# A change to a kernel

A Trainium2 kernel in raw Bass. Each change is traced through the code before it is run; then its result is given, and at the end why.

## The inputs

From the reference program:

~~~python
D_MODEL = 1024
BATCH = 1
SEQ = 512
DEPTH = 2
DEC_BATCH = 8
DEC_SEQ = 1
PAST_LEN = 2048
PAGE_SIZE = 128
N_A = DEPTH // 2
N_B = DEPTH - N_A
RWKV_HEAD = 64
RWKV_H = D_MODEL // RWKV_HEAD
DECAY_LORA = 64
AAA_LORA = 64
N_MIX = 6
GN_EPS = 64e-5
MLA_H = 8
QK_NOPE = 128
QK_ROPE = 64
V_HEAD = 128
Q_LORA = 384
KV_LORA = 256
ROPE_THETA = 10000.0
ATTN_SCALE = (QK_NOPE + QK_ROPE) ** -0.5
Q_BLOCK = 128
EPS = 1e-6
kernel_name = "yoco_rwkv7_mla_step"
_drawn_inputs = setup_inputs
def setup_inputs(seed: int = 0) -> dict:
    key = jax.random.key(seed)
    ks = iter(jax.random.split(key, 64))
    def nrm(shape, scale=1.0):
        return jax.random.normal(next(ks), shape, jnp.float32) * scale
    D = D_MODEL
    n_pages = PAST_LEN // PAGE_SIZE
    n_used = DEC_BATCH * n_pages
    n_phys = n_used + n_used // 4
    page_table = jax.random.permutation(next(ks), n_phys)[:n_used].reshape(DEC_BATCH, n_pages).astype(jnp.int32)
    H, K = RWKV_H, RWKV_HEAD
    return {
        "x_prompt": nrm((BATCH, SEQ, D)),
        "x_sample": nrm((DEC_BATCH, DEC_SEQ, D)),
        "c_prompt": nrm((BATCH, D)),
        "c_sample": nrm((DEC_BATCH, D)),
        "state_wkv": nrm((N_A, DEC_BATCH, H, K, K), 0.3),
        "state_shift": nrm((N_A, DEC_BATCH, D)),
        "cache_kv_latent": nrm((n_phys, PAGE_SIZE, KV_LORA)),
        "cache_k_rope": nrm((n_phys, PAGE_SIZE, QK_ROPE)),
        "page_table": page_table,
        "ada_w": nrm((DEPTH, D, 3 * D), 0.5 * D ** -0.5),
        "ada_b": nrm((DEPTH, 3 * D), 0.02),
        "norm_pre": 1.0 + nrm((DEPTH, D), 0.02),
        "norm_post": 1.0 + nrm((DEPTH, D), 0.02),
        "a_mu": jax.random.uniform(next(ks), (N_A, N_MIX, D), jnp.float32),
        "a_w_in": nrm((N_A, 4, D, D), D ** -0.5),
        "a_w0": -2.0 + nrm((N_A, D), 0.5),
        "a_w1": nrm((N_A, D, DECAY_LORA), D ** -0.5),
        "a_w2": nrm((N_A, DECAY_LORA, D), 0.5 * DECAY_LORA ** -0.5),
        "a_a0": nrm((N_A, D), 0.3),
        "a_a1": nrm((N_A, D, AAA_LORA), D ** -0.5),
        "a_a2": nrm((N_A, AAA_LORA, D), 0.5 * AAA_LORA ** -0.5),
        "a_k_k": 0.85 + nrm((N_A, D), 0.02),
        "a_k_a": 1.0 + nrm((N_A, D), 0.02),
        "a_r_k": nrm((N_A, H, K), 0.1),
        "a_gn_w": 1.0 + nrm((N_A, D), 0.02),
        "a_gn_b": nrm((N_A, D), 0.02),
        "a_w_out": nrm((N_A, D, D), D ** -0.5),
        "kv_ada_w": nrm((D, 2 * D), 0.5 * D ** -0.5),
        "kv_ada_b": nrm((2 * D,), 0.02),
        "kv_norm": 1.0 + nrm((D,), 0.02),
        "kv_w_a": nrm((D, KV_LORA + QK_ROPE), D ** -0.5),
        "kv_a_norm": 1.0 + nrm((KV_LORA,), 0.02),
        "kv_w_b": nrm((KV_LORA, MLA_H, QK_NOPE + V_HEAD), KV_LORA ** -0.5),
        "b_w_in": nrm((N_B, D, Q_LORA + MLA_H * V_HEAD), D ** -0.5),
        "b_q_norm": 1.0 + nrm((N_B, Q_LORA), 0.02),
        "b_w_q": nrm((N_B, Q_LORA, MLA_H, QK_NOPE + QK_ROPE), Q_LORA ** -0.5),
        "b_w_out": nrm((N_B, MLA_H * V_HEAD, D), (MLA_H * V_HEAD) ** -0.5),
    }
def setup_inputs(seed=0):
    import zlib
    import numpy as np
    out = dict(_drawn_inputs(seed))
    spreads = {}
    factors = {'norm_post': 4.63, 'a_gn_w': 6.062, 'a_gn_b': 6.429, 'kv_norm': 3.155, 'b_q_norm': 6.515}
    for name, (base, spread) in spreads.items():
        noise = np.random.default_rng([zlib.crc32(name.encode()), seed]).standard_normal(out[name].shape)
        drawn = base * np.exp(spread * noise) if base else spread * noise
        out[name] = __import__('jax').numpy.asarray(drawn.astype(out[name].dtype))
    for name, factor in factors.items():
        out[name] = (out[name] * factor).astype(out[name].dtype)
    return out
~~~

## The kernel

This version passes the check below. Parts that the changes do not touch are left out, as marked.

~~~python
from contextlib import ExitStack
import numpy as np
import concourse.bass as bass
from concourse import mybir
F32 = mybir.dt.float32
I32 = mybir.dt.int32
ALU = mybir.AluOpType
ACT = mybir.ActivationFunctionType
AX_X = mybir.AxisListType.X
P = 128
D = 1024
KT = D // P
T = 512
NS = 8
N = T + NS
HALF = N // 2
HD = 64
PAIRS = D // P
# ... lines 19 to 27 left out
H = 8
# ... lines 29 to 38 left out
PAST = NPAGES * PAGE
NEG = -1e30
(V_PRE0, V_PRE1, V_POST0, V_POST1, V_MU, V_W0, V_A0, V_KK, V_KA, V_RK, V_GNW, V_GNB, V_KVN) = (
    0, 1, 2, 3, 4, 10, 11, 12, 13, 14, 15, 16, 17)
NVEC = 18
ADA_COLS = 512
ADA_GROUPS = 8 * D // ADA_COLS
ADA_MT = ADA_COLS // P
# ... lines 47 to 52 stand in the diff
def build(nc, d, o):
    ctx = ExitStack()
    with ctx:
        def sb(name, shape, dt=F32):
            return ctx.enter_context(nc.sbuf_tensor(name, shape, dt))
        def sem(name):
            return ctx.enter_context(nc.semaphore(name))
        ring = sb("ring", [P, 3, 4096])
# ... lines 61 to 65 left out
        ident = sb("ident", [P, P])
        ones = sb("ones", [P, P])
        cT = sb("cT", [P, KT, 1 + NS])
        adab = sb("adab", [P, MOD_TILES])
        mod = sb("mod", [P, MOD_TILES, 1 + NS])
        A0 = sb("A0", [P, KT, 1 + NS])
        decbuf = sb("decbuf", [P, 8, PAIRS, NS])
# ... lines 73 to 82 left out
        cutX = cutter(ring[:, 2, :], 4096)
# ... lines 84 to 98 left out
        S = cutA(P)
# ... lines 100 to 119 left out
        lora1 = ring[:, 2, 0:KT * P].rearrange("p (k e) -> p k e", k=KT)
        shin = ring[:, 2, KT * P:KT * P + KT * NS].rearrange("p (k n) -> p k n", k=KT)
        shout = ring[:, 2, 1200:1200 + KT * (1 + NS)].rearrange("p (k n) -> p k n", k=KT)
        pj = ctx.enter_context(nc.psum_tensor("pj", [P, 2, 2, 512], F32))
        bk = ctx.enter_context(nc.psum_tensor("bk", [P, 4, 512], F32))
        pjs = [pj[:, s, :, 0:HALF] for s in range(2)]
        def two(ap):
            return ap.rearrange("p (a n) -> p a n", a=2)
        Sd = XM[:, 0, :, :].rearrange("p k n -> p (k n)")[:, 0:HD * HD].rearrange("p (i j) -> p i j", i=HD)
        Wd1 = XM[:, 1, :, :].rearrange("p k n -> p (k n)")[:, 0:HD * HD].rearrange("p (i j) -> p i j", i=HD)
        Wd2 = XM[:, 2, :, :].rearrange("p k n -> p (k n)")[:, 0:HD * HD].rearrange("p (i j) -> p i j", i=HD)
        cut0b = cutter(R2[:, :, :].rearrange("p a b -> p (a b)"), KT * N)
        dturn = cut0b(6 * P).rearrange("p (q j) -> p q j", q=6)
        dq = cut0b(6 * HD).rearrange("p (q j) -> p q j", q=6)
        sa = cut0b(HD)
        yd = cut0b(HD)
        bst, bag, rsd = cut0b(6), cut0b(2), cut0b(1)
        ydt = cut0b(P)
# ... lines 138 to 175 left out
        CKg = [R1g[:, 0:4096], ring[:, 0, :], ring[:, 1, :]]
        CRg = [ring[:, 2, i * 1024:(i + 1) * 1024] for i in range(3)]
# ... lines 178 to 180 left out
        KC = [x.rearrange("p (a k) -> p a k", a=2) for x in (ring[:, 2, 3072:4096], qag[:, 0:1024])]
        KR = [decbuf[:, :, :, :].rearrange("p a b c -> p (a b c)")[0:ROPE], qag[0:ROPE, 1024:1536]]
        WO = [ring[:, 1, :], R1g[:, 0:4096]]
        ptab = sb("ptab", [P, NS], I32)
        pidx = sb("pidx", [P, NS], I32)
        prow = sb("prow", [P, 1])
        s_const = sem("constants_loaded")
# ... lines 188 to 193 stand in the diff
        s_ss = sem("square_sums_done")
        s_ms = sem("mean_squares_ready")
        s_rstd = sem("rstd_ready")
        s_xm = sem("mixed_input_ready")
        s_l1 = sem("lora1_loaded")
        s_hid = sem("lora_hidden_products")
        s_hida = sem("lora_hidden_by_act")
# ... lines 201 to 205 left out
        s_pjm = sem("projection_slot_filled")
# ... lines 207 to 232 left out
        s_adb = sem("later_ada_tiles_stored")
# ... lines 234 to 241 left out
        s_ydm = sem("decode_y_moved")
        s_ydt = sem("decode_y_turned")
# ... lines 244 to 282 left out
        s_ds = sem("decode_scores_done")
        s_dsd = sem("decode_softmax_by_dve")
        s_dsp = sem("decode_max_all_partitions")
        s_dsa = sem("decode_exp_done")
        s_dn = sem("decode_sums_done")
        s_dv = sem("decode_values_done")
        s_dvd = sem("decode_latent_ready")
        s_qpd = sem("decode_q_rope_moved")
# ... lines 291 to 300 stand in the diff
            return 5 * (n // TT) + n % TT + 1
        def used(n):
            name, g = stream[n]
            if name == "ada":
                return s_wu, n + 1
            return {"w_out": (s_om, 4 * g + 4), "kv_w_a": (s_kvm, 5), "b_w_in": (s_bm, QT + 4 * g),
                    "w_q": (s_bm, B_K if g else B_PE), "uk": (s_bm, B_L + 1)}[name]
        block = ctx.enter_context(nc.Block())
        def counter(eng, own):
            count = {}
            def mark(ins, s=None):
                s = own if s is None else s
                count[id(s)] = count.get(id(s), 0) + 1
                ins.then_inc(s, 1)
                return s, count[id(s)]
            def then(ins, s=None):
                eng.wait_ge(*mark(ins, s))
            return then, mark
        def store_state(sp, m):
            sp.wait_ge(s_Soa, m + 1)
            for h in range(2):
                sp.dma_start(o["wkv_p"][2 * m + h], Sout[h * HD:(h + 1) * HD, h * HD:(h + 1) * HD]).then_inc(s_Sst, 16)
        @block.sync
        def _(sp):
            for name, dst in (("ident", ident[:, :]), ("ones", ones[:, :]), ("vecs", vecs[:, :, :]),
# ... lines 326 to 346 stand in the diff
            sp.dma_start(R0[:, :, :], d["xT"]).then_inc(s_xr, 16)
            sp.dma_start(Sd, d["Sd"]).then_inc(s_sd, 16)
            for n, (name, g) in enumerate(stream):
                if n >= 3:
                    sp.wait_ge(*used(n - 3))
                src = d[name][g]
                sp.dma_start(ring[:, n % 3, 0:src.shape[1]], src).then_inc(s_w[n % 3], 16)
            sp.wait_ge(s_kvn, 5)
            for n in range(NS):
                if n >= 1:
                    sp.wait_ge(s_dv, n)
                sp.dma_start(ckr[0:1, :], kvn[n:n + 1, TT, 0:KVL]).then_inc(s_ckr, 16)
                if n >= NS - 2:
                    i = n - (NS - 2)
                    sp.dma_start(WO[i], d["b_w_out"][i]).then_inc(s_bw[i], 16)
            sp.wait_ge(s_res, 2)
            sp.dma_start(o["y"], R0[:, :, :]).then_inc(s_y, 16)
            sp.wait_ge(s_y, 16)
            sp.wait_ge(s_Sst, 32 * PAIRS)
            sp.wait_ge(s_store, 16)
            sp.wait_ge(s_dso, 16)
            sp.wait_ge(s_kvo, 160)
        @block.scalar
        def _(act):
# ... lines 371 to 391 left out
            def prep(m, part):
                v = m % 2
                if part == "r":
                    act.wait_ge(s_pjm, NUSE * m + U_R + 1)
# ... lines 396 to 401 left out
                if part == "k":
                    act.wait_ge(s_pjm, NUSE * m + U_K + 1)
                    mark(A(two(kT), pjs[1], ACT.Identity))
                    mark(A(two(sqk), pjs[1], ACT.Square, scale=vecs[:, V_KK, m:m + 1]), s_ra)
                if part == "v":
                    act.wait_ge(s_pjm, NUSE * m + U_V + 1)
                    mark(A(two(vT), pjs[0], ACT.Identity), s_ra)
                if part == "g":
                    act.wait_ge(s_pjm, NUSE * m + U_G + 1)
# ... lines 411 to 413 left out
                if part == "wa":
                    act.wait_ge(s_pjm, NUSE * m + U_W + 1)
# ... lines 416 to 418 left out
                    act.wait_ge(s_pjm, NUSE * m + U_A + 1)
# ... lines 420 to 431 left out
                if part == "tv":
                    act.wait_ge(s_pjm, NUSE * m + U_TV + 1)
                    act.wait_ge(s_zero, 1)
                    mark(A(Vx[v].rearrange("p c (h x) -> p c h x", x=HD)[:, :, 0:3:2, :],
                           pj[:, 0, 0, :].rearrange("p (c h x) -> p c h x", c=TT, h=2), ACT.Identity), s_ra)
                if part == "tb":
                    act.wait_ge(s_pjm, NUSE * m + U_TB + 1)
                    mark(A(BK[v].rearrange("p a c j -> p a (c j)"), pj[:, 1, :, :], ACT.Identity), s_ra)
            def scan(m, ch):
                pr = slice((ch % 2) * C, (ch % 2) * C + C)
                n = 4 * (NCH * m + ch)
                act.wait_ge(s_sc, n + 1)
                if ch == 0 and m >= 1:
# ... lines 445 to 447 left out
                mark(A(SAx[pr].rearrange("p (h x) -> p h x", x=HD)[:, 0:3:2, :],
                       bk[pr, 0, 0:P].rearrange("p (h x) -> p h x", h=2), ACT.Identity), s_sce)
            def norm(m):
# ... lines 451 to 457 left out
                then(A(ysq, bk[:, 1, :], ACT.Ln, scale=1.0 / HD, bias=GN_EPS))
# ... lines 459 to 461 left out
            for m in range(PAIRS):
                more = m + 1 < PAIRS
                if more:
                    for part in ("r", "k", "v", "g", "wa"):
                        prep(m + 1, part)
                for ch in range(NCH):
                    scan(m, ch)
                    if more and ch == 1:
                        prep(m + 1, "kk")
                    if more and ch == 2:
                        prep(m + 1, "cum")
                    if more and ch == 6:
                        prep(m + 1, "tv")
                norm(m)
                if more:
                    prep(m + 1, "tb")
            act.wait_ge(s_yT, PAIRS)
            act.wait_ge(s_pp, 3 * PAIRS)
            act.wait_ge(s_Sst, 32 * PAIRS)
# ... lines 481 to 484 left out
            def ada(n):
                g = stream[n][1]
                act.wait_ge(s_wu, n + 1)
                for t in range(ADA_MT):
                    mark(A(mod[:, ADA_MT * g + t, :], bk[:, n % 2, 9 * t:9 * t + 9], ACT.Identity,
                           bias=adab[:, ADA_MT * g + t:ADA_MT * g + t + 1]), s_adb)
            def turn_factors():
                act.wait_ge(s_dt, 1)
                mark(A(dturn[0:HD, 0:4, :], pj[0:HD, 0, 0, :].rearrange("p (q j) -> p q j", q=4), ACT.Identity))
                then(A(dturn[0:HD, 4:6, :], pj[0:HD, 0, 1, 0:256].rearrange("p (q j) -> p q j", q=2), ACT.Identity))
# ... lines 495 to 501 stand in the diff
            act.wait_ge(s_dd, 5)
            then(A(rsd, bag[:, 1:2], ACT.Ln, bias=GN_EPS))
            mark(A(rsd, rsd, ACT.Exp, scale=-0.5), s_dr)
# ... lines 505 to 512 stand in the diff
                    mark(A(two(SQ[:, t, :]), pjs[t % 2], ACT.Square), s_nq)
                    mark(A(two(Y[:, t, :]), pjs[t % 2], ACT.Identity), s_oa)
            nn = [0]
            def rstd(x):
                nn[0] += 1
                act.wait_ge(s_nd, nn[0])
                then(A(x, x, ACT.Ln))
# ... lines 520 to 527 left out
            for k in range(KT):
                mark(A(H1[:, k, 0:T], HN[:, k, 0:T], ACT.Identity, scale=A0[:, k, 0:1], bias=mod[:, M_SH1 + k, 0:1]), s_hha)
            for t in range(5):
                n = P if t < TT else NS
                act.wait_ge(s_kvm, t + 1)
                then(A(rtmp[0:n, 0:KVL], pj[0:n, t % 2, 0, 0:KVL], ACT.Square, accum_out=kss[0:n, 0:1]), s_kva)
# ... lines 534 to 580 left out
            def cache_turned(n):
# ... lines 582 to 584 left out
                mark(A(KC[n % 2], pj[:, 0, :, :], ACT.Identity), s_kta)
# ... lines 586 to 593 left out
                if n + 1 < NSTEP:
                    row_exp(n + 1)
                if s >= 1 and g == 1:
                    decode_exp(s - 1)
            decode_exp(NS - 1)
            out_tiles(1)
            rstd(st)
        @block.tensor
# ... lines 602 to 608 stand in the diff
                w = ring[:, g % 2, :].rearrange("p (k e) -> p k e", k=KT)
                for t in range(ADA_MT):
                    for k in range(KT):
                        last = mm(bk[:, g % 2, 9 * t:9 * t + 9], w[:, k, t * P:(t + 1) * P], cT[:, k, :],
                                  start=(k == 0), stop=(k == KT - 1))
                last.then_inc(s_ada_mm, 1)
                if g == 1:
                    pe.wait_ge(s_sq, 1)
                    for k in range(KT):
                        for a in range(2):
                            last = mm(pj[:, 0, a, 0:HALF], ones[:, :], R2[:, k, a * HALF:(a + 1) * HALF],
# ... lines 620 to 622 left out
            for e in range(2):
                pe.wait_ge(s_xm, e + 1)
                for k in range(KT):
                    for a in range(2):
                        last = mm(pj[e * LORA:(e + 1) * LORA, e, a, 0:HALF], lora1[:, k, e * LORA:(e + 1) * LORA],
                                  XM[:, e, k, a * HALF:(a + 1) * HALF], start=(k == 0), stop=(k == KT - 1))
                last.then_inc(s_hid, 1)
            def project(m, e):
                s = e % 2
                if m == 0:
                    pe.wait_ge(s_xm, (5, 6, 3, 4)[e])
                if e == U_R:
                    pe.wait_ge(s_pw[m % 2], 32 * (m // 2 + 1))
                    if m >= 1:
                        pe.wait_ge(s_ra, 7 * m - 1)
                    else:
                        pe.wait_ge(s_hida, 2)
                if e == U_K and m >= 1:
                    pe.wait_ge(s_ra, 7 * m)
                if e == U_V:
                    pe.wait_ge(s_ra, 7 * m + 1)
                if e == U_G:
                    pe.wait_ge(s_ra, 7 * m + 2)
                w = ring[:, m % 2, :].rearrange("p (e k c) -> p e k c", e=4, k=KT)
                for k in range(KT):
                    for a in range(2):
                        last = mm(pj[:, s, a, 0:HALF], w[:, e, k, :], XM[:, e, k, a * HALF:(a + 1) * HALF],
                                  start=(k == 0), stop=(k == KT - 1))
                last.then_inc(s_pjm, 1)
            def lora(m, e):
# ... lines 653 to 660 left out
                for a in range(2):
                    last = mm(pj[:, e, a, 0:HALF], lora2[r, m % 2, :], lhid[r, a * HALF:(a + 1) * HALF],
                              start=True, stop=True)
                last.then_inc(s_pjm, 1)
            def head_sums(m, which):
# ... lines 666 to 671 left out
                for a in range(2):
                    last = mm(pj[:, which, a, 0:HALF], bones, x[:, a * HALF:(a + 1) * HALF], start=True, stop=True)
                last.then_inc(s_pjm, 1)
            def turn_v(m):
                pe.wait_ge(s_rd, 3 * m + 2)
                for t in range(TT):
                    last = tr(pj[:, 0, 0, t * P:(t + 1) * P], vT[:, t * P:(t + 1) * P], ident[:, :])
                last.then_inc(s_pjm, 1)
            def turn_bk(m):
                pe.wait_ge(s_pd, 4 * m + 4)
                pe.wait_ge(s_rd, 3 * m + 3)
                for a, x in ((0, cum), (1, sqk)):
                    for t in range(TT):
                        last = tr(pj[:, 1, a, t * P:(t + 1) * P], x[:, t * P:(t + 1) * P], ident[:, :])
                last.then_inc(s_pjm, 1)
            def chunk_products(m):
# ... lines 688 to 692 left out
                for half in range(2):
                    for h in range(2):
                        r = slice(h * HD, (h + 1) * HD)
                        for u in range(4):
                            t, cp = 2 * half + u // 2, u % 2
                            ch = 2 * t + cp
                            for a, x in ((0, Bt), (1, Kt_)):
                                c0 = (u // 2) * 256 + a * P
                                last = mm(bk[cp * C:(cp + 1) * C, 2 * half + h, c0:c0 + P], x[r, ch * C:(ch + 1) * C],
                                          AR[v][r, ch, :, :].rearrange("p a t -> p (a t)"), start=True, stop=True)
                        last.then_inc(s_M, 1)
                pe.wait_ge(s_Me, 5 * m + 2)
                for h in range(2):
                    r = slice(h * HD, (h + 1) * HD)
                    for ch in range(NCH):
                        t, cp = ch // 2, ch % 2
                        last = mm(bk[cp * C:(cp + 1) * C, h, t * C:(t + 1) * C], AR[v][r, ch, 0, :],
                                  Bt[r, ch * C:(ch + 1) * C], start=True, stop=True)
# ... lines 711 to 715 left out
                        last = mm(bk[r, out, b * C:(b + 1) * C], lhsT[r, b, :], rhs_[r, b, :], start=True, stop=True)
                return last
            def level_z(m, l):
                pe.wait_ge(s_Te, (NLEV + 1) * m + l + 1)
                blocks(0, Mab, Tt).then_inc(s_Z, 1)
            def level_t(m, l):
                pe.wait_ge(s_Ze, NLEV * m + l + 1)
# ... lines 723 to 728 stand in the diff
                pr = slice(cp * C, (cp + 1) * C)
                n = NCH * m + ch
                both = lambda x: x.rearrange("p (h x) -> p h x", x=HD)[:, 0:3:2, :]
                pe.wait_ge(s_Se, n + m + 1)
                if ch == 0:
                    pe.wait_ge(s_Te, (NLEV + 1) * (m + 1))
                mm(bk[pr, 3, 0:P], AR[v][:, ch, 0, :], S, start=True, stop=False)
                for h in range(2):
# ... lines 737 to 747 stand in the diff
                y = bk[:, 2, ch * C:(ch + 1) * C]
                mm(y, S, AR[v][:, ch, 1, :], start=True, stop=False)
                for h in range(2):
                    mm(y, SAx[pr, h * HD:h * HD + P], MM[pr, h * TT + t, 1, :], start=False, stop=False)
                    last = mm(y, Vx[v][pr, t, h * HD:h * HD + P], MM[pr, h * TT + t, 3, :],
                              start=False, stop=(h == 1))
                last.then_inc(s_sc, 1)
            def norm(m):
# ... lines 756 to 758 left out
                tr(bk[:, 3, 0:P], S, ident[:, :]).then_inc(s_So, 1)
# ... lines 760 to 770 left out
            for m in range(PAIRS):
                more = m + 1 < PAIRS
                chunk_products(m)
                if more:
                    project(m + 1, 0)
                for l in range(NLEV):
                    level_z(m, l)
                    if more:
# ... lines 779 to 783 left out
                for ch in range(NCH):
                    scan(m, ch)
                    if more and ch == 0:
                        head_sums(m + 1, 0)
                    if more and ch == 4:
                        head_sums(m + 1, 1)
                    if more and ch == 5:
                        turn_v(m + 1)
                norm(m)
                if more:
                    turn_bk(m + 1)
            def arrived(n):
                pe.wait_ge(s_w[n % 3], 16 * (n // 3 + 1))
            pe.wait_ge(s_yT, PAIRS)
            pe.wait_ge(s_Soa, PAIRS)
            pe.wait_ge(s_pp, 3 * PAIRS)
            for q in range(6):
# ... lines 801 to 807 stand in the diff
                w = ring[:, n % 3, :].rearrange("p (k e) -> p k e", k=KT)
                for t in range(ADA_MT):
                    for k in range(KT):
# ... lines 811 to 819 stand in the diff
                return i
            def out_tiles(layer, src):
                for t in range(KT):
                    if layer == 0:
                        n = SI[("w_out", t // 4)]
                        arrived(n)
                        w = ring[:, n % 3, :]
                        if t == 0:
# ... lines 828 to 836 left out
                    for k in range(KT):
                        for a in range(2):
                            last = mm(pj[:, t % 2, a, 0:HALF], w[:, k, (t % 4) * P:(t % 4 + 1) * P],
# ... lines 840 to 851 left out
            n = SI[("kv_w_a", 0)]
            arrived(n)
            kw = ring[:, n % 3, 0:KT * 384].rearrange("p (k e) -> p k e", k=KT)
            pe.wait_ge(s_hh, 2)
            pe.wait_ge(s_oa, KT)
            def kv_turn(t):
# ... lines 858 to 861 left out
                for a in range(3):
                    last = tr(bk[:, 2, a * c:(a + 1) * c], kvn[0:c, t, a * P:(a + 1) * P], ident[0:c, 0:c])
                last.then_inc(s_kvt, 1)
            for t in range(5):
# ... lines 866 to 868 left out
                for k in range(KT):
                    last = mm(pj[0:c, t % 2, 0, 0:384], HK[:, k, t * P:t * P + c], kw[:, k, :],
# ... lines 871 to 877 left out
            for t in range(QT + KT):
                g = 0 if t < QT else 1 + (t - QT) // 4
                n = SI[("b_w_in", g)]
# ... lines 881 to 883 left out
                w = ring[:, n % 3, 0:KT * wid].rearrange("p (k e) -> p k e", k=KT)
# ... lines 885 to 888 left out
                for k in range(KT):
                    for a in range(2):
                        last = mm(pj[:, t % 2, a, 0:HALF], w[:, k, e * P:(e + 1) * P], H1[:, k, a * HALF:(a + 1) * HALF],
# ... lines 892 to 900 left out
            for u in range(16):
                n = SI[("w_q", u // 8)]
                arrived(n)
                w = ring[:, n % 3, 0:QT * D].rearrange("p (k e) -> p k e", k=QT)
# ... lines 905 to 914 left out
                for k in range(QT):
                    for a in range(2):
                        last = mm(pj[:, slot, a, 0:HALF], w[:, k, e * P:(e + 1) * P], qa[:, k, a * HALF:(a + 1) * HALF],
                                  start=(k == 0), stop=(k == QT - 1))
                last.then_inc(s_bm, 1)
            n = SI[("uk", 0)]
            arrived(n)
            uk = ring[:, n % 3, 0:2048].rearrange("p (a e) -> p a e", a=2)
            ukT = ring[:, n % 3, 2048:4096].rearrange("p (h c) -> p h c", h=H)
# ... lines 924 to 937 left out
            for a in range(2):
                for h in range(H):
                    c0 = (a * H + h) * NS
                    last = mm(bk[:, 2, c0:c0 + NS], ukT[:, h, a * P:(a + 1) * P], QN[:, h, T:N], start=True, stop=True)
# ... lines 942 to 950 left out
            def turn_rows(n):
                pe.wait_ge(s_sd2, n + 1)
                pe.wait_ge(s_pa1, n)
                for b in range(n % TT + 1):
                    last = tr(bk[:, 1, b * P:(b + 1) * P], PN[:, b * P:(b + 1) * P], ident[:, :])
# ... lines 956 to 964 left out
            def turn_cache(n):
# ... lines 966 to 971 left out
                for k in range(4):
                    ks = slice(k * P, (k + 1) * P)
                    for a in range(2):
                        tr(pj[:, 0, a, ks], CK[v][:, 4 * g + k, a * P:(a + 1) * P], ident[:, :])
                    last = tr(pj[0:ROPE, 1, 0, ks], CR[v][:, 4 * g + k, :], ident[:, :])
                last.then_inc(s_kt, 1)
            def cache_scores(n):
# ... lines 979 to 983 left out
                for k in range(4):
                    ks = slice(k * P, (k + 1) * P)
                    out = pj[:, 1, 1, (4 * g + k) * H:(4 * g + k + 1) * H]
# ... lines 987 to 990 left out
                if g == TT - 1:
                    out = pj[0:1, 1, 1, NPAGES * H:(NPAGES + 1) * H]
# ... lines 993 to 1032 left out
        def _(pool):
# ... lines 1034 to 1038 left out
            then(G.tensor_scalar(omka, vecs[:, V_KA, :], -1.0, 1.0, ALU.mult, ALU.add), s_zp)
            then(G.memset(SAx[:, HD:2 * HD], 0.0), s_zero)
            then(G.memset(Vx[0][:, :, HD:2 * HD], 0.0), s_zero)
            then(G.memset(Vx[1][:, :, HD:2 * HD], 0.0), s_zero)
            for m in range(PAIRS):
# ... lines 1044 to 1049 left out
                then(G.tensor_scalar(kmT, aT, col(V_KA), omka[:, m:m + 1], ALU.mult, ALU.add))
# ... lines 1051 to 1061 left out
            bi = lambda q: dq[:, q, :].unsqueeze(1).to_broadcast([P, HD, HD])
            bj = lambda x: x.unsqueeze(2).to_broadcast([P, HD, HD])
# ... lines 1064 to 1084 left out
        def _(dve):
# ... lines 1086 to 1088 left out
            def ada(g):
                dve.wait_ge(s_ada_mm, g + 1)
                mark(V.tensor_tensor(mod[:, ADA_MT * g:ADA_MT * (g + 1), :],
                                     bk[:, g % 2, 0:36].rearrange("p (t n) -> p t n", n=9),
                                     adab[:, ADA_MT * g:ADA_MT * (g + 1)].unsqueeze(2).to_broadcast([P, ADA_MT, 9]),
                                     ALU.add), s_ada_out)
            ada(0)
            ada(1)
            dve.wait_ge(s_ss, 1)
            then(V.tensor_scalar(two(stat), pjs[0], 1.0 / D, EPS, ALU.mult, ALU.add), s_ms)
# ... lines 1099 to 1107 stand in the diff
            for k in range(KT):
                mark(V.tensor_scalar(R1[:, k, 0:T], R1[:, k, 0:T], A0[:, k, 0:1], mod[:, M_SH0 + k, 0:1],
                                     ALU.mult, ALU.add))
            then(V.tensor_tensor(R1[:, :, T:N], R1[:, :, T:N], A0[:, :, 1:9], ALU.mult))
            then(V.tensor_tensor(R1[:, :, T:N], R1[:, :, T:N], mod[:, M_SH0:M_SH0 + KT, 1:9], ALU.add))
            then(V.tensor_copy(shout, R1[:, :, T - 1:N]), s_shout)
            mark(V.tensor_tensor(R2[:, :, 1:T], R1[:, :, 0:T - 1], R1[:, :, 1:T], ALU.subtract))
# ... lines 1115 to 1117 left out
            for n, (e, dst) in enumerate(((4, 0), (5, 1), (2, 2), (3, 3), (0, 0), (1, 1))):
                if n >= 4:
                    dve.wait_ge(s_hid, n - 3)
                for k in range(KT):
                    last = V.scalar_tensor_tensor(XM[:, dst, k, :], R2[:, k, :], vecs[:, V_MU + e, k:k + 1],
                                                  R1[:, k, :], ALU.mult, ALU.add)
# ... lines 1124 to 1127 left out
            then(V.tensor_scalar(lhid[0:LORA], lhid[0:LORA], -2.0, 1.0, ALU.mult, ALU.add), s_hidr)
            def chunk(x, t0=0):
                return x[:, 0:T].rearrange("p (c t) -> p c t", c=NCH)
            def prep(m, part):
                v = m % 2
                col = lambda n: vecs[:, n, m:m + 1]
                if part == "g":
                    dve.wait_ge(s_pa, 4 * m + 1)
                    if m >= 1:
                        dve.wait_ge(s_pp, 3 * m)
                        dve.wait_ge(s_pjm, NUSE * m)
                    then(V.tensor_tensor(two(gT[v]), pjs[1], two(gT[v]), ALU.mult), s_rd)
                if part == "cum":
                    dve.wait_ge(s_pa, 4 * m + 2)
                    dve.wait_ge(s_mask, 112)
                    then(V.tensor_tensor_scan(cum, scanm, sg, 0.0, ALU.mult, ALU.add))
                    then(V.tensor_tensor(cumx, cum, sg, ALU.subtract), s_pd)
                if part == "ss":
                    dve.wait_ge(s_pjm, NUSE * m + U_SS + 1)
# ... lines 1147 to 1153 left out
                if part == "bon":
                    dve.wait_ge(s_pjm, NUSE * m + U_BO + 1)
# ... lines 1156 to 1165 left out
                if part == "bh":
                    pcb = pc[:, v, :].unsqueeze(2).to_broadcast([P, NCH, C])
                    then(V.tensor_tensor(chunk(cum), chunk(Bt), pcb, ALU.mult))
                    then(V.tensor_tensor(chunk(sqk), chunk(Kt_), pcb, ALU.mult), s_pd)
            def masks(m):
                if m == 0:
                    dve.wait_ge(s_store, 16)
                for n in range(4):
                    half, h = n // 2, n % 2
                    dve.wait_ge(s_M, 5 * m + n + 1)
                    b0 = h * TT + 2 * half
                    then(V.tensor_tensor(MM[:, b0:b0 + 2, :, :].rearrange("p b q t -> p b (q t)"),
                                         bk[:, n, :].rearrange("p (b x) -> p b x", b=2),
                                         maskM.unsqueeze(1).to_broadcast([P, 2, 256]), ALU.mult), s_Me)
                dve.wait_ge(s_M, 5 * m + 5)
                then(V.tensor_tensor(Mab.rearrange("p (h b) t -> p h b t", h=2),
                                     bk[:, 0:2, 0:256].rearrange("p h (b t) -> p h b t", b=TT),
                                     lowm.unsqueeze(1).unsqueeze(1).to_broadcast([P, 2, TT, C]), ALU.mult), s_Me)
                idb = id64.unsqueeze(1).to_broadcast([P, BLK, C])
                for x, dst, a in ((MM[:, :, 0, :], Tt, 1), (Mab, Tm, 0)):
                    then(V.scalar_tensor_tensor(dst, x, -1.0, lv1[:, a, :].unsqueeze(1).to_broadcast([P, BLK, C]),
                                                ALU.mult, ALU.mult))
                    then(V.tensor_tensor(dst, dst, idb, ALU.add), s_Te if a else None)
            def level_z(m, l):
                dve.wait_ge(s_Z, NLEV * m + l + 1)
                then(V.tensor_tensor(Zt, bk[:, 0, :].rearrange("p (b t) -> p b t", b=BLK),
                                     lvm[:, l, :].unsqueeze(1).to_broadcast([P, BLK, C]), ALU.mult), s_Ze)
# ... lines 1193 to 1195 left out
                mark(V.tensor_tensor(Tt, Tt, bk[:, 2, :].rearrange("p (b t) -> p b t", b=BLK), ALU.subtract), s_Te)
                if l < NLEV - 1:
                    dve.wait_ge(s_T, n + 2)
                    mark(V.tensor_tensor(Tm, Tm, bk[:, 1, :].rearrange("p (b t) -> p b t", b=BLK), ALU.subtract))
            def scan(m, ch):
                v = m % 2
                n = 4 * (NCH * m + ch)
                dve.wait_ge(s_sc, n + 3)
# ... lines 1204 to 1209 stand in the diff
                then(V.scalar_tensor_tensor(yc, bk[:, 0, :], -1.0 / HD, yc, ALU.mult, ALU.add), s_gnd)
                dve.wait_ge(s_gna, 3 * m + 3)
                then(V.tensor_tensor(yc, yc, ysq, ALU.mult))
                then(V.tensor_scalar(yc, yc, vecs[:, V_GNW, m:m + 1], vecs[:, V_GNB, m:m + 1], ALU.mult, ALU.add))
                then(V.tensor_tensor(yc, yc, bon[v][:, 0:T], ALU.add))
                then(V.tensor_tensor(R1[:, m, 0:T], yc, gT[v][:, 0:T], ALU.mult), s_yT)
            for part in ("g", "cum", "ss", "kk", "rk", "bon", "ar", "bt", "bh"):
                prep(0, part)
            for m in range(PAIRS):
                more = m + 1 < PAIRS
# ... lines 1220 to 1223 left out
                for l in range(NLEV):
                    level_z(m, l)
                    if more and l == 3:
                        prep(m + 1, "g")
                    level_t(m, l)
                if more:
                    prep(m + 1, "cum")
                for ch in range(NCH):
# ... lines 1232 to 1237 stand in the diff
            bi = lambda q: dq[:, q, :].unsqueeze(1).to_broadcast([P, HD, HD])
            bj = lambda x: x.unsqueeze(2).to_broadcast([P, HD, HD])
            dve.wait_ge(s_pt, 16)
            dve.wait_ge(s_cb, 128)
            then(V.tensor_scalar(pidx[:, :], ptab[:, :], 8.0, prow[:, 0:1], ALU.mult, ALU.add), s_pidx)
            dve.wait_ge(s_dq, 32)
            dve.wait_ge(s_sd, 16)
            then(V.tensor_tensor(Wd1, Sd, bi(3), ALU.mult), s_dd)
            then(V.tensor_reduce(sa, Wd1, AX_X, ALU.add))
# ... lines 1247 to 1250 left out
            then(V.tensor_tensor(Sd, Sd, Wd2, ALU.add), s_dd)
            then(V.tensor_tensor(Wd1, Sd, bi(0), ALU.mult))
            then(V.tensor_reduce(yd, Wd1, AX_X, ALU.add))
# ... lines 1254 to 1257 left out
            dve.wait_ge(s_ydt, 1)
            r1d = R1[:, :, T:N]
            bc = lambda x: x.unsqueeze(2).to_broadcast([P, KT, NS])
            then(V.tensor_tensor(r1d, pj[:, 1, 0, 0:HD].rearrange("p (m s) -> p m s", m=PAIRS), bc(vecs[:, V_GNW, :]), ALU.mult))
            then(V.tensor_tensor(r1d, r1d, bc(vecs[:, V_GNB, :]), ALU.add))
            then(V.tensor_tensor(r1d, r1d, decbuf[:, 6, :, :], ALU.add))
            then(V.tensor_tensor(r1d, r1d, decbuf[:, 7, :, :], ALU.mult), s_r1)
            nn = [0]
            def mean(width):
                nn[0] += 1
                dve.wait_ge(s_ns, nn[0])
                then(V.tensor_scalar(two(st), bk[:, 2:4, 0:HALF], 1.0 / width, EPS, ALU.mult, ALU.add), s_nd)
                return nn[0]
            all_k = lambda x: x.unsqueeze(1).to_broadcast([P, KT, N])
            b9 = lambda x: x.unsqueeze(2).to_broadcast([P, KT, 9])
            def residual(layer, gate, post):
                n = mean(D)
                then(V.tensor_tensor(A0[:, :, :], mod[:, gate:gate + KT, :], b9(vecs[:, post, :]), ALU.mult))
                dve.wait_ge(s_na, n)
                dve.wait_ge(s_oa, KT * (layer + 1))
                then(V.tensor_tensor(Y, Y, all_k(st), ALU.mult))
                dve.wait_ge(s_xr, 16)
                for k in range(KT):
# ... lines 1281 to 1287 stand in the diff
                then(V.tensor_scalar(a[:, :, :], mod[:, sc:sc + KT, :], 1.0, None, ALU.add))
                then(V.tensor_tensor(a[:, :, :], a[:, :, :], b9(vecs[:, g, :]), ALU.mult))
            dve.wait_ge(s_na, n)
            then(V.tensor_tensor(HN, R0[:, :, :], all_k(st), ALU.mult), s_hh)
            for k in range(KT):
                mark(V.tensor_scalar(HK[:, k, 0:T], HN[:, k, 0:T], A1[:, k, 0:1], mod[:, M_SHK + k, 0:1], ALU.mult, ALU.add))
            dve.wait_ge(s_dso, 16)
            for x, a, sh, nm in ((H1, A0, M_SH1, None), (HK, A1, M_SHK, s_hh)):
                then(V.tensor_tensor(x[:, :, T:N], HN[:, :, T:N], a[:, :, 1:9], ALU.mult))
                then(V.tensor_tensor(x[:, :, T:N], x[:, :, T:N], mod[:, sh:sh + KT, 1:9], ALU.add), nm)
            for t in range(5):
                c = P if t < TT else NS
                ps = pj[0:c, t % 2, 0, :]
                dve.wait_ge(s_kva, t + 1)
                then(V.tensor_scalar(kss[0:c, 1:2], kss[0:c, 0:1], 1.0 / KVL, EPS, ALU.mult, ALU.add), s_kvd)
                mark(V.tensor_tensor(kvn[0:c, t, 256:320], ps[:, 256:320], cosN[0:c, t, :], ALU.mult))
                then(V.tensor_tensor(rt64[0:c], ps[:, 320:384], sinN[0:c, t, :], ALU.mult))
                then(V.tensor_tensor(kvn[0:c, t, 256:320], kvn[0:c, t, 256:320], rt64[0:c], ALU.add))
# ... lines 1306 to 1309 left out
            for t in range(KT):
                dve.wait_ge(s_ba, QT + t + 1)
                then(V.tensor_tensor(two(GATE[:, t, :]), two(GATE[:, t, :]), pjs[(QT + t) % 2], ALU.mult), s_bd)
                if t == 0:
                    dve.wait_ge(s_na, n)
                    then(V.tensor_tensor(qa, qa, st.unsqueeze(1).to_broadcast([P, QT, N]), ALU.mult))
# ... lines 1316 to 1320 left out
            for i in range(4):
# ... lines 1322 to 1324 left out
                then(V.tensor_tensor(QP[:, i, :], QP[:, i, :], rtmp, ALU.add), s_bd)
            def rows(n):
# ... lines 1327 to 1329 left out
                then(V.tensor_tensor(bk[:, 0, w - P:w], bk[:, 0, w - P:w], causal, ALU.add))
# ... lines 1331 to 1338 left out
            def cache_turned(n):
# ... lines 1340 to 1342 left out
                mark(V.tensor_copy(KR[n % 2], pj[0:ROPE, 1, 0, :]), s_ktd)
            def decode_max(s):
                dve.wait_ge(s_ds, 5 * s + 5)
                dve.wait_ge(s_dv, s)
                mark(V.tensor_copy(scb[:, 0:NPAGES, :], pj[:, 1, 1, 0:NPAGES * H].rearrange("p (g h) -> p g h", g=NPAGES)))
                then(V.memset(scb[:, NPAGES, :], NEG))
                then(V.tensor_copy(scb[0:1, NPAGES, :], pj[0:1, 1, 1, NPAGES * H:(NPAGES + 1) * H]))
                then(V.tensor_reduce(dmx, scb.rearrange("p g h -> p h g"), AX_X, ALU.max), s_dsd)
            def decode_sum(s):
                dve.wait_ge(s_dsp, s + 1)
                then(V.tensor_tensor(scb, scb, dmg.unsqueeze(1).to_broadcast([P, NPAGES + 1, H]), ALU.subtract), s_dsd)
                dve.wait_ge(s_dsa, s + 1)
                then(V.tensor_reduce(dsum, scb.rearrange("p g h -> p h g"), AX_X, ALU.add), s_dsd)
            def decode_latent(s):
# ... lines 1357 to 1359 left out
                then(V.tensor_tensor(olat[:, :, :, s], bk[:, 3, 2 * H:4 * H].rearrange("p (a h) -> p a h", a=2),
                                     drc.unsqueeze(1).to_broadcast([P, 2, H]), ALU.mult), s_dvd)
# ... lines 1362 to 1383 left out
def host_layout(i):
# ... lines 1385 to 1397 left out
    r["cT"] = np.ascontiguousarray(c.T.reshape(KT, P, 1 + NS).transpose(1, 0, 2))
    r["shiftT"] = np.ascontiguousarray(i["state_shift"][0].T.reshape(KT, P, NS).transpose(1, 0, 2))
    ada = np.concatenate([i["ada_w"][0], i["ada_w"][1], i["kv_ada_w"]], 1)
    r["ada"] = cols(ada, ADA_COLS).reshape(ADA_GROUPS, P, 4096)
    r["adab"] = np.ascontiguousarray(np.concatenate([i["ada_b"][0], i["ada_b"][1], i["kv_ada_b"]]).reshape(MOD_TILES, P).T)
# ... lines 1403 to 1407 left out
    r["w_in"] = np.ascontiguousarray(w.reshape(4, KT, P, PAIRS, P).transpose(3, 2, 0, 1, 4)).reshape(PAIRS, P, 4096)
# ... lines 1409 to 1411 left out
    r["lora2"] = np.ascontiguousarray(l2.reshape(P, PAIRS, P).transpose(1, 0, 2))
    st = i["state_wkv"][0].reshape(NS, PAIRS, 2, HD, HD).transpose(2, 1, 0, 3, 4)
    r["Sd"] = np.ascontiguousarray(st.reshape(P, HD, HD))
    r["w_out"] = cols(i["a_w_out"][0], 512).reshape(2, P, 4096)
    r["b_w_out"] = cols(i["b_w_out"][0], 512).reshape(2, P, 4096)
    swap = np.r_[ROPE // 2:ROPE, 0:ROPE // 2]
    kva = i["kv_w_a"]
    r["kv_w_a"] = cols(np.concatenate([kva, kva[:, KVL + swap]], 1), 384).reshape(1, P, KT * 384)
# ... lines 1420 to 1447 left out
    r["ident"] = np.eye(P, dtype=f)
# ... lines 1449 to 1456 left out
    hb = np.arange(P) // HD
# ... lines 1458 to 1460 left out
OUTS = {"shift": (P, KT, 1 + NS), "wkv_p": (2 * PAIRS, HD, HD), "wkv_s": (P, HD, HD), "ckv": (N, KVL),
        "kpe": (N, ROPE), "y": (P, KT, N)}
def kernel(**inputs):
# ... lines 1464 to 1474 left out
    wkv_s = np.asarray(r["out_wkv_s"]).reshape(2, PAIRS, NS, HD, HD).transpose(2, 1, 0, 3, 4).reshape(1, NS, 2 * PAIRS, HD, HD)
# ... lines 1476 to 1478 left out
~~~

## The check

Each version is built for the chip and then run in the instruction-level simulator with its race detector on. The run must end, and the outputs must be finite and agree with the reference within bounds. A version can fail by a data race, a semaphore race, a deadlock, NaN or inf, wrong values, a read of memory that it has not written, or a refusal by the build. The simulator fills memory that was never written with NaN and refuses most reads of bytes that still belong to an earlier tile. The race detector takes semaphore waits and drains, with what follows from them, as order. Queue order serves between TensorE's matmuls and transposes, except in the row-tile case below; on another engine it does not order a compute instruction's write after an earlier compute instruction's read, whatever the distance. It also counts as data races, when nothing orders them, two engines on one PSUM bank and 32-partition quadrant, reads included; two matmuls from different row tiles of one tiling mode into one bank and quadrant; and two Pool instructions in which different Q7 cores both read or both write the same 16 partitions, the cores being counted from each operand's start partition. A wait on an engine's compute instruction covers its earlier compute instructions. Most reads of SBUF or PSUM bytes last written under another tensor's name are refused, padding included.

## Change 1, to the kernel above

~~~diff
--- before.py
+++ after.py
@@ -47,6 +47,8 @@
 MOD_TILES = 8 * KT
 M_SH0, M_SC0, M_G0, M_SH1, M_SC1, M_G1, M_SHK, M_SCK = (KT * i for i in range(8))
 E05 = float(np.exp(np.float32(-0.5)))
+ADA_FIRST = 4
+ADA_PAIRS = PAIRS + 1
 U_R, U_K, U_V, U_G, U_W, U_A, U_SS, U_BO, U_TV, U_TB = range(10)
 NUSE = 10
 ARENA = 9580
@@ -188,6 +190,7 @@
         s_mask = sem("masks_loaded")
         s_x = sem("x_loaded")
         s_ada = [sem("ada_group_loaded0"), sem("ada_group_loaded1")]
+        s_adl = [sem("ada_group_between_pairs0"), sem("ada_group_between_pairs1")]
         s_ada_mm = sem("ada_products_done")
         s_ada_out = sem("ada_tiles_stored")
         s_sq = sem("squares_ready")
@@ -291,10 +294,10 @@
         s_ckr = sem("decode_new_row_moved")
         s_do = sem("decode_output_done")
         s_y = sem("result_stored")
-        stream = [("ada", g) for g in range(6, ADA_GROUPS)] + [("w_out", 0), ("w_out", 1), ("kv_w_a", 0),
+        stream = [("ada", g) for g in range(ADA_FIRST + ADA_PAIRS, ADA_GROUPS)] + [("w_out", 0), ("w_out", 1), ("kv_w_a", 0),
                   ("b_w_in", 0), ("b_w_in", 1), ("b_w_in", 2), ("w_q", 0), ("w_q", 1), ("uk", 0)]
         SI = {key: n for n, key in enumerate(stream)}
-        NST = len(stream)
+        NADA = SI[("w_out", 0)]
         B_Q, B_PE, B_K, B_V, B_L = 11, 19, 27, 35, 43
         NSTEP = TT * H
         def scored(n):
@@ -326,21 +329,32 @@
                               ("adab", adab[:, :]), ("cT", cT[:, :, :])):
                 sp.dma_start(dst, d[name]).then_inc(s_const, 16)
             sp.dma_start(R0[:, :, :], d["xT"]).then_inc(s_x, 16)
-            for g in range(6):
+            for g in range(ADA_FIRST):
                 if g >= 2:
                     sp.wait_ge(s_ada_mm, g - 1)
                 sp.dma_start(ring[:, g % 2, :], d["ada"][g]).then_inc(s_ada[g % 2], 16)
-            for m in range(PAIRS):
-                if m < 2:
-                    sp.wait_ge(s_ada_mm, 5 + m)
-                else:
-                    sp.wait_ge(s_pjm, NUSE * (m - 2) + U_A + 1)
+            def pair_weights(m):
                 sp.dma_start(ring[:, m % 2, :], d["w_in"][m]).then_inc(s_pw[m % 2], 16)
                 sp.dma_start(lora2[:, m % 2, :], d["lora2"][m]).then_inc(s_pw[m % 2], 16)
-                if m >= 2:
-                    store_state(sp, m - 2)
-            store_state(sp, PAIRS - 2)
-            store_state(sp, PAIRS - 1)
+            def ada_group(j):
+                sp.dma_start(ring[:, (j + 1) % 2, :], d["ada"][ADA_FIRST + j]).then_inc(s_adl[(j + 1) % 2], 16)
+            for m in range(2):
+                sp.wait_ge(s_ada_mm, ADA_FIRST - 1 + m)
+                pair_weights(m)
+            sp.wait_ge(s_pjm, U_A + 1)
+            pair_weights(2)
+            for m in range(PAIRS):
+                if m + 1 < PAIRS:
+                    sp.wait_ge(s_pjm, NUSE * (m + 1) + U_A + 1)
+                    ada_group(m)
+                    sp.wait_ge(s_ada_mm, ADA_FIRST + m + 1)
+                    if m + 3 < PAIRS:
+                        pair_weights(m + 3)
+                    if m + 1 == PAIRS - 1:
+                        ada_group(PAIRS - 1)
+                        ada_group(PAIRS)
+                store_state(sp, m)
+            sp.wait_ge(s_ada_mm, ADA_FIRST + ADA_PAIRS)
             sp.wait_ge(s_yT, PAIRS)
             sp.wait_ge(s_pp, 3 * PAIRS)
             sp.wait_ge(s_pa, 4 * PAIRS)
@@ -495,7 +509,7 @@
                 for hp in range(2):
                     act.dma_start(dq[hp * HD:(hp + 1) * HD], dturn[0:HD, :, hp * HD:(hp + 1) * HD]).then_inc(s_dq, 16)
             turn_factors()
-            for n in range(5):
+            for n in range(NADA):
                 ada(n)
             act.wait_ge(s_dd, 4)
             act.dma_start(o["wkv_s"], Sd).then_inc(s_dso, 16)
@@ -505,8 +519,6 @@
             act.wait_ge(s_dd, 6)
             for hp in range(2):
                 act.dma_start(ydt[0:HD, hp * HD:(hp + 1) * HD], yd[hp * HD:(hp + 1) * HD]).then_inc(s_ydm, 16)
-            for n in range(5, 10):
-                ada(n)
             def out_tiles(layer):
                 for t in range(KT):
                     act.wait_ge(s_om, KT * layer + t + 1)
@@ -602,7 +614,7 @@
         def _(pe):
             mm, tr = nc.tensor.matmul, nc.tensor.transpose
             pe.wait_ge(s_const, 80)
-            for g in range(6):
+            for g in range(ADA_FIRST):
                 pe.wait_ge(s_ada[g % 2], 16 * (g // 2 + 1))
                 if g >= 2:
                     pe.wait_ge(s_ada_out, g - 1)
@@ -723,6 +735,24 @@
                 blocks(2, Tm, Zt).then_inc(s_T, 1)
                 if l < NLEV - 1:
                     blocks(1, Zt, Tm).then_inc(s_T, 1)
+            def ada_half(m, ch, half):
+                if m + 1 < PAIRS:
+                    j, t = m, ch - 4
+                else:
+                    j, t = m + ch // 4, ch % 4
+                if t < 0:
+                    return
+                if t == 0 and half == 0:
+                    pe.wait_ge(s_adl[(j + 1) % 2], 16 * (j // 2 + 1))
+                    if j >= 2:
+                        pe.wait_ge(s_ada_out, ADA_FIRST + j - 1)
+                w = ring[:, (j + 1) % 2, :].rearrange("p (k e) -> p k e", k=KT)
+                c0 = 300 + 36 * (j % 2) + 9 * t
+                for k in range(half * KT // 2, (half + 1) * KT // 2):
+                    last = mm(pj[:, 0, 1, c0:c0 + 9], w[:, k, t * P:(t + 1) * P], cT[:, k, :],
+                              start=(k == 0), stop=(k == KT - 1))
+                if t == ADA_MT - 1 and half == 1:
+                    last.then_inc(s_ada_mm, 1)
             def scan(m, ch):
                 v = m % 2
                 t, cp = ch // 2, ch % 2
@@ -737,11 +767,13 @@
                     last = mm(bk[pr, 3, h * HD:(h + 1) * HD], MM[pr, h * TT + t, 2, :],
                               Vx[v][pr, t, h * P:h * P + HD], start=False, stop=(h == 1))
                 last.then_inc(s_sc, 1)
+                ada_half(m, ch, 0)
                 pe.wait_ge(s_sce, 2 * n + 1)
                 for h in range(2):
                     last = mm(bk[pr, 0, h * HD:(h + 1) * HD], Tt[pr, h * TT + t, :], rhs[pr, h * HD:(h + 1) * HD],
                               start=True, stop=True)
                 last.then_inc(s_sc, 1)
+                ada_half(m, ch, 1)
                 pe.wait_ge(s_sce, 2 * n + 2)
                 mm(bk[:, 1, 0:P], BK[v][pr, 0, t, :], both(SAx[pr]), start=True, stop=False)
                 mm(bk[:, 1, 0:P], BK[v][pr, 1, t, :], both(Vx[v][pr, t, :]), start=False, stop=True).then_inc(s_sc, 1)
@@ -801,7 +833,7 @@
                 last = tr(pj[0:HD, 0, q // 4, (q % 4) * P:(q % 4 + 1) * P], decbuf[:, q, :, :].rearrange("p m s -> p (m s)"),
                           ident[:, :])
             last.then_inc(s_dt, 1)
-            for n in range(10):
+            for n in range(NADA):
                 arrived(n)
                 if n >= 2:
                     pe.wait_ge(s_adb, ADA_MT * (n - 1))
@@ -811,9 +843,8 @@
                         last = mm(bk[:, n % 2, 9 * t:9 * t + 9], w[:, k, t * P:(t + 1) * P], cT[:, k, :],
                                   start=(k == 0), stop=(k == KT - 1))
                 last.then_inc(s_wu, 1)
-                if n == 6:
-                    pe.wait_ge(s_ydm, 32)
-                    tr(pj[:, 1, 0, 0:HD], ydt[0:HD, :], ident[0:HD, 0:HD]).then_inc(s_ydt, 1)
+            pe.wait_ge(s_ydm, 32)
+            tr(pj[:, 1, 0, 0:HD], ydt[0:HD, :], ident[0:HD, 0:HD]).then_inc(s_ydt, 1)
             def sums(src, k, last):
                 for a in range(2):
                     i = mm(bk[:, 2 + a, 0:HALF], ones[:, :], src[:, k, a * HALF:(a + 1) * HALF], start=(k == 0), stop=last)
@@ -1099,9 +1130,9 @@
             dve.wait_ge(s_rstd, 1)
             dve.wait_ge(s_x, 16)
             then(V.tensor_tensor(R1[:, :, :], R0[:, :, :], stat.unsqueeze(1).to_broadcast([P, KT, N]), ALU.mult))
-            for g in range(2, 6):
+            for g in range(2, ADA_FIRST):
                 ada(g)
-            dve.wait_ge(s_ada_out, 6)
+            dve.wait_ge(s_ada_out, ADA_FIRST)
             then(V.tensor_scalar(A0[:, :, :], mod[:, M_SC0:M_SC0 + KT, :], 1.0, None, ALU.add))
             then(V.tensor_tensor(A0[:, :, :], A0[:, :, :],
                                  vecs[:, V_PRE0, :].unsqueeze(2).to_broadcast([P, KT, 9]), ALU.mult))
@@ -1204,6 +1235,14 @@
                 then(V.tensor_tensor(stmp, bk[:, 1, 0:P], bones, ALU.mult))
                 dve.wait_ge(s_sc, n + 4)
                 then(V.scalar_tensor_tensor(S, S, pc[:, v, ch:ch + 1], stmp, ALU.mult, ALU.add), s_Se)
+            def ada_between(j):
+                g = ADA_FIRST + j
+                dve.wait_ge(s_ada_mm, g + 1)
+                c0 = 300 + 36 * (j % 2)
+                mark(V.tensor_tensor(mod[:, ADA_MT * g:ADA_MT * (g + 1), :],
+                                     pj[:, 0, 1, c0:c0 + 36].rearrange("p (t n) -> p t n", n=9),
+                                     adab[:, ADA_MT * g:ADA_MT * (g + 1)].unsqueeze(2).to_broadcast([P, ADA_MT, 9]),
+                                     ALU.add), s_ada_out)
             def norm(m):
                 v = m % 2
                 dve.wait_ge(s_gnp, 2 * m + 1)
@@ -1232,6 +1271,8 @@
                     scan(m, ch)
                     if more and 1 <= ch <= 7:
                         prep(m + 1, (None, "ss", "kk", "rk", "bon", "ar", None, "bt")[ch])
+                    if ch == 7 or (ch == 3 and not more):
+                        ada_between(m + (ch == 7 and not more))
                 if more:
                     prep(m + 1, "bh")
                 norm(m)
@@ -1281,7 +1322,7 @@
                     mark(V.scalar_tensor_tensor(R0[:, k, 0:T], Y[:, k, 0:T], A0[:, k, 0:1], R0[:, k, 0:T], ALU.mult, ALU.add))
                 then(V.tensor_tensor(Y[:, :, T:N], Y[:, :, T:N], A0[:, :, 1:9], ALU.mult))
                 then(V.tensor_tensor(R0[:, :, T:N], R0[:, :, T:N], Y[:, :, T:N], ALU.add), s_res)
-            dve.wait_ge(s_adb, 40)
+            dve.wait_ge(s_adb, ADA_MT * NADA)
             residual(0, M_G0, V_POST0)
             n = mean(D)
             for a, sc, g in ((A0, M_SC1, V_PRE1), (A1, M_SCK, V_KVN)):
~~~

### Trace

**Step 1. The hunks in order.**
- Constants: `ADA_FIRST = 4`, `ADA_PAIRS = PAIRS + 1 = 9`.
- New semaphores `s_adl[0..1]`.
- `stream` now starts at ada group 13, so `NADA = 3`. `NST` goes.
- Sync queue: 4 leading ada groups, then `pair_weights` and `ada_group` interleaved on ring slots 0 and 1.
- Scalar: `ada(n)` for 3 groups, and the second loop of five is removed.
- TensorE prologue: 4 groups.
- TensorE `ada_half`: writes `pj[:, 0, 1, 300:372]` and reads `ring` and `cT`. It is called twice in each `scan`.
- TensorE after the pairs: 3 groups, with the `ydt` transpose placed after the loop.
- Vector: `ada` for groups 0 to 3, the `s_ada_out` wait becomes 4, and `ada_between` is new (reads `pj`, writes `mod`). The `s_adb` wait becomes 12.

**Step 2. Do the group counts cover every tile?** The prologue does groups 0..3, the scans do 4..12 (j = 0..8), and the stream does 13..15, which makes 16 = `ADA_GROUPS`. `A0` needs `M_SC0` = tiles 8..15 and the shift needs tiles 0..7. Groups 0..3 give tiles 0..15, so four groups suffice there. The last three groups increment `s_adb` 3·4 = 12 times, matching `ADA_MT * NADA`. TensorE's `s_adb` waits are at n = 2 only, value 4, which is met by n = 0.

**Step 3. Ring slots.** `ada_group(j)` fills slot (j+1)%2.
- First trip, m=0: the sync queue waits `s_pjm` ≥ 10+U_A+1 = 16, so pair 1's projections and lora products are done and slot 1 is free. It loads group j=0, waits `s_ada_mm` ≥ 5, then loads pair 3's weights into slot 1.
- Middle trip, m=3: slot 0 held pair 4. It is overwritten after pair 4's U_A, and pair 6 follows after `s_ada_mm` ≥ 8.
- m=6: j=6 goes to slot 1 after pair 7's U_A. After `s_ada_mm` ≥ 11, j=7 goes to slot 0 (group j=5 consumed) and j=8 to slot 1 (group j=6 consumed).

The ring writes are ordered. The final `s_ada_mm` ≥ 13 guards the stream's first loads.

**Step 4. Do the load waits match?** `s_adl[1]` gets j = 0,2,4,6,8. The wait for j=8 is 16·5 = 80, and five loads give 80. `s_adl[0]` gets j = 1,3,5,7, and the wait for j=7 is 64. Consecutive loads on one of these semaphores are separated by an `s_ada_mm` wait, since the earlier group's matmuls must first have waited for its load. No two DMAs in flight share one.

**Step 5. Is there a wait cycle?** Group j=m is consumed from ch 4 of pair m. Its load needs pair m+1's U_A, and `head_sums(m + 1, 0)` is issued at ch 0. The exact lora placement is in omitted lines, but U_A precedes U_SS in the `s_pjm` numbering. Pair m+3's weights are needed only in iteration m+2. `store_state(m)` waits on pair m's state, which does not need a later load. No cycle appears.

**Step 6. Accumulation bits.** The Trainium skill's PSUM page says that a first matmul clears the written bits of the whole bank in its quadrants. Could something clear them between k=3 and k=4 of an ada tile? Between `ada_half(m, ch, 0)` and `ada_half(m, ch, 1)` TensorE issues only two matmuls into `bk[pr, 0, ...]`. `head_sums` and `turn_v` come after `scan` returns. Each tile's eight products finish inside one chunk, so the values accumulate properly. Earlier finished columns keep their data.

**Step 7. Who else uses bank `pj[:, 0, 1]` for m < 7?** `head_sums(m+1, 0)` writes columns 0:260 there at ch 0. The Vector part "ss" reads after its `scan(m, 1)`. TensorE's ch 4 first waits `s_Se` ≥ 9m+5, which comes from Vector's `scan(m, 3)`, later than "ss", so that read is covered. `turn_v` and the "tv" read use `pj[:, 0, 0]`, another bank. `head_sums(m+1, 1)` uses slot 1. The body of the Scalar part "kk" is left out and is not guessed at.

**Step 8. Is `ada_between(m)` finished before TensorE returns to that bank?** It is issued on Vector after `scan(m, 7)`. The next writer is `project(m + 2, 0)`, behind `chunk_products(m + 1)`, which has `pe.wait_ge(s_Me, 5 * m + 2)` for its own m. Those increments come from `masks(m + 1)`, later on Vector than `ada_between(m)`, so the read is covered. For m=6 the same wait in `chunk_products(7)` protects `ada_half(7, 0, 0)`.

**Step 9. The last pair, m=7.** Here j = 7 + ch//4 and t = ch%4. Chunks 0..3 produce j=7 in columns 336:372, and chunks 4..7 produce j=8 in columns 300:336. Both are in the same bank, `pj[:, 0, 1]`. Vector reads j=7 with `ada_between(7)` after its `scan(7, 3)`. Does TensorE wait for that read before starting j=8 at ch 4?
- `pe.wait_ge(s_Se, n + m + 1)` with n=60 asks for 68. Eight state resets plus 60 chunk updates make 68, so the wait is met by the final `S` update of Vector's `scan(7, 3)`. `ada_between(7)` follows that update on Vector, so it is not covered.
- In `ada_half(7, 4, 0)`, `pe.wait_ge(s_ada_out, ADA_FIRST + j - 1)` asks for 11. The count is 4 after the prologue and 5+j after `ada_between(j)`, so 11 means j=6 is stored. `ada_between(7)` would give 12.
- `s_adl[1]` ≥ 80 concerns only the DMA.

**Step 10. Does another path order them?** `ada_half(7, 4, 1)` follows `s_sce` ≥ 2·60+1. That increment is Scalar or Vector work omitted in part, but it comes after the first half's matmuls, which have already been issued. Conversely, Vector's read waits `s_ada_mm` ≥ 12, signalled at ch 3 and before ch 4's matmuls, so the read is not forced after them either. Vector's read of 336:372 and TensorE's write of 300:309 cover all four quadrants of one bank and have no order. The two column sets separate the bytes but not the bank, and the Trainium skill's PSUM page says that disjoint columns of one bank and quadrant still collide.

**Step 11. The rest, briefly.** `turn_factors` reuses the bank after `s_yT` ≥ 8, later than `ada_between(8)`. The `ydt` transpose waits `s_ydm` ≥ 32, and Scalar reaches its DMAs after only three `ada(n)`, which TensorE has issued before it. A vector read of PSUM with one PSUM input and fp32 is legal. `mod` is written before the later gates are read.

**Step 12. Forecast.** The counts, ring slots and written bits hold. The two-column alternation relies on a wait two groups back, which suffices between pairs only because `s_Me` intervenes. Inside pair 7 nothing intervenes between j=7's read and j=8's first product. The detector should report a PSUM bank conflict between `ada_between(7)` and `ada_half(7, 4, 0)`, with finite and probably correct values otherwise.

Verdict before the run: it fails with a data race (chance of passing: 4 in 100).

### Result

The version failed with a data race.

~~~text
PsumBankConflict: PSUM bank conflict (core 0): DVE READ(pj) and the earlier PE WRITE(pj) both use PSUM bank 1, partitions 0-31, and nothing orders them: the earlier instruction is PE instruction #4026 and engine DVE is only synchronized with PE instructions through #4021.
Prior Instruction I-5928 :  PE Matmult out=[dt.float32@pj_set+812:[[2048, 128], [1, 9]]] in=[dt.float32@cT_set+9:[[72, 128], [1, 9]], dt.float32@ring_set+4608:[[12288, 128], [1, 128]]] start_tensor_calc=False stop_tensor_calc=False tile_size=(128, 128) tile_position=(0, 0) 
Current Instruction I-10184 : DVE TensorTensor wait:S[ada_products_done]>=12 out=[dt.float32@mod_set+396:[[576, 128], [1, 36]]] in=[dt.float32@pj_set+848:[[2048, 128], [1, 36]], dt.float32@adab_set+44:[[64, 128], [1, 4], [0, 9]]] op=AluOpType.add  update:S[ada_tiles_stored]++1
~~~

## Trying a fix

Steps 9 and 10 found this. The PE write at pj+812 is column 300 of j=8; the DVE read at pj+848 is column 336, `ada_between(7)`. Its wait for 12 products reaches only PE #4021, before #4026. Writer-side wait needed: `s_ada_out` of `ADA_FIRST + j`, here 12.

~~~diff
--- before.py
+++ after.py
@@ -745,6 +745,5 @@
                 if t == 0 and half == 0:
                     pe.wait_ge(s_adl[(j + 1) % 2], 16 * (j // 2 + 1))
-                    if j >= 2:
-                        pe.wait_ge(s_ada_out, ADA_FIRST + j - 1)
+                    pe.wait_ge(s_ada_out, ADA_FIRST + j)
                 w = ring[:, (j + 1) % 2, :].rearrange("p (k e) -> p k e", k=KT)
                 c0 = 300 + 36 * (j % 2) + 9 * t
~~~

Group j now starts only after group j-1 has been read, so the bank has one user at chunk 4 of pair 7. No cycle appears: `ada_between(7)` needs the products signalled in chunk 3, and at j=0 the prologue already supplies count 4. For j=1..7 the awaited read belongs to the previous pair. The remaining risk is a second conflict in left-out code, such as a reader of slot 0, that this one hid. Chance of passing: 88 in 100.

The patched version passed the check.

The run confirms that waiting for group j-1's read orders the pair 7 conflict and hides no second fault in the simulator; the patched version was not run on a chip. It cures the fault; TensorE now holds j=8's products, and what stands behind them in its queue, until that read is done. Another place is a wait for `s_ada_out` ≥ 12 before chunk 4 of pair 7. "12 products" is loose: `s_ada_mm` rises once per group, each of 32 matmuls. Nor is it that wait which sets the limit of #4021. Vector's `scan(7, 3)` has already waited `s_sc` ≥ n + 4 for chunk 3's last product into `y`, which TensorE issues after the product that raises `s_ada_mm` to 12. Neither wait reaches chunk 4's products.

## Why change 1 failed

The rule, from the check and the Trainium skill's PSUM page, is that two engines' accesses to one bank and quadrant conflict even at disjoint columns when nothing orders them. A chip can be harmed: when the accesses overlap, that page gives a collision error and wrong read data.

Before the change, the stream's two-back `s_adb` wait was enough because `bk[:, n % 2, ...]` alternates banks.

The trace in hindsight. Steps 9 and 10 decided it, and their counts hold. Two sentences do not hold as written, though neither changes the verdict. Step 10 says that the `s_sce` increment comes after the first half's matmuls; only TensorE's wait for it does, since the work behind it is released by the `s_sc` increment that stands before `ada_half(m, ch, 0)`. Step 12 says that the two-back wait suffices between pairs only because `s_Me` intervenes; for j up to 6 the `s_Se` wait at chunk 4 also covers the previous pair's `ada_between`.

The eight state resets counted in Step 9 rest on left-out lines, as do the order of `masks` in Step 8, the lora placement in Step 5 and the Scalar part "kk" in Step 7. The patched version's pass shows no fault in the simulator from those doubts. It adds no wait in `project`, so its pass also agrees with Step 8, where the earlier `s_Me` wait protects the reuse of slot 0. "Probably correct values" in Step 12 was not tested for the failing version.

To carry over. When PSUM products alternate between column ranges of one bank instead of between banks, check that some wait, direct or through other work, orders the producer after the other engine's read of the immediately preceding group, above all in the last trip where two groups run back to back.
